# A change to a kernel

A Trainium2 kernel in Tile. Each change is traced through the code before it is run; then its result is given, and at the end why.

## The inputs

From the reference program:

~~~python
D_MODEL = 1024
BATCH = 1
SEQ = 1024
DEPTH = 1
D_MIX = D_MODEL
D_SSM = D_MIX // 2
D_DN = D_MIX - D_SSM
SSM_GROUP = 16
SSM_GROUPS = D_SSM // SSM_GROUP
SSM_STATE = 64
DN_HEAD_DIM = 128
DN_HEADS = D_DN // DN_HEAD_DIM
DN_CONV = 4
DN_CHUNK = 64
PLE_DIM = 256
NORM_EPS = 1e-6
SPLIT_1 = D_SSM
SPLIT_2 = SPLIT_1 + D_SSM
SPLIT_3 = SPLIT_2 + D_DN
SPLIT_4 = SPLIT_3 + D_DN
SPLIT_5 = SPLIT_4 + D_DN
SPLIT_6 = SPLIT_5 + D_DN
SPLIT_7 = SPLIT_6 + DN_HEADS
D_IN_PROJ = SPLIT_7 + DN_HEADS
kernel_name = "hymba_s5_gated_deltanet_block"
~~~

The reference program's inputs, by name, type and shape:

~~~text
x: float32 [1, 1024, 1024]
p: float32 [1, 1, 1024, 256]
norm_mix_g: float32 [1, 1024]
w_in: float32 [1, 1024, 3080]
ssm_A_re: float32 [1, 32, 64]
ssm_A_im: float32 [1, 32, 64]
ssm_B_re: float32 [1, 32, 64, 16]
ssm_B_im: float32 [1, 32, 64, 16]
ssm_C_re: float32 [1, 32, 16, 64]
ssm_C_im: float32 [1, 32, 16, 64]
ssm_D: float32 [1, 512]
ssm_log_dt: float32 [1, 32]
ssm_w_glu: float32 [1, 512, 512]
ssm_b_glu: float32 [1, 512]
dn_conv_w: float32 [1, 4, 1536]
dn_A_log: float32 [1, 4]
dn_dt_bias: float32 [1, 4]
dn_norm_g: float32 [1, 128]
w_out: float32 [1, 1024, 1024]
w_ple_proj: float32 [1, 256, 1024]
ple_norm_g: float32 [1, 1024]
w_ple_gate: float32 [1, 1024, 1024]
final_norm_g: float32 [1024]
~~~

## The kernel

This version passes the check below. Parts that the changes do not touch are left out, as marked.

~~~python
import math
from contextlib import ExitStack
import concourse.bass as bass
import concourse.tile as tile
from concourse import mybir
from concourse._compat import with_exitstack
F32 = mybir.dt.float32
F32R = mybir.dt.float32r
I32 = mybir.dt.int32
AF = mybir.ActivationFunctionType
ALU = mybir.AluOpType
PSUM = bass.MemoryType.PSUM
DRAM = bass.MemoryType.DRAM
P = 128
L = 1024
DM = 1024
EPS = 1e-6
NT = 29
FW = 3072
@with_exitstack
def hymba_block_kernel(ctx: ExitStack, tc: tile.TileContext, A: dict, out: bass.AP, dbg=None):
    nc = tc.nc
    V, G, S, PE, SP = nc.vector, nc.gpsimd, nc.scalar, nc.tensor, nc.sync
    cp = ctx.enter_context(tc.tile_pool(name="cp", bufs=1))
    tp = ctx.enter_context(tc.tile_pool(name="tp", bufs=NT))
    fp = ctx.enter_context(tc.tile_pool(name="fp", bufs=3))
    wp = ctx.enter_context(tc.tile_pool(name="wp", bufs=2))
    vp = ctx.enter_context(tc.tile_pool(name="vp", bufs=4))
    sp = ctx.enter_context(tc.tile_pool(name="sp", bufs=4))
    dp = ctx.enter_context(tc.tile_pool(name="dp", bufs=3))
    pm = ctx.enter_context(tc.tile_pool(name="pm", bufs=2, space=PSUM))
    ps = ctx.enter_context(tc.tile_pool(name="ps", bufs=1, space=PSUM))
    px = ctx.enter_context(tc.tile_pool(name="px", bufs=3, space=PSUM))
    pz = ctx.enter_context(tc.tile_pool(name="pz", bufs=2, space=PSUM))
    dr = ctx.enter_context(tc.tile_pool(name="dr", bufs=1, space=DRAM))
    def T(name, dt=F32, shape=None):
        return tp.tile(shape or [P, 1024], dt, tag="T", name=name)
    class T3:
        def __init__(self):
            self.left = []
        def __call__(self, name, dt=F32, shape=None):
            if not self.left:
                t = fp.tile([P, FW], F32, tag="F", name=name)
                self.left = [t[:, 1024 * i:1024 * i + 1024] for i in range(3)]
            v = self.left.pop(0)
            if dt is not F32:
                v = v.bitcast(dt)
            if shape is None:
                return v
            n = "abcd"[:len(shape) - 1]
            return v.rearrange(f"p ({' '.join(n)}) -> p {' '.join(n)}", **dict(zip(n[1:], shape[2:])))
    TF = T3()
    def TV(name, dt=F32, shape=None):
        return vp.tile(shape or [P, 1024], dt, tag="V", name=name)
    def T2(name, dt=F32, shape=None):
        return sp.tile(shape or [P, 512], dt, tag="T2", name=name)
    def C(name, shape, dt=F32):
        return cp.tile(shape, dt, tag=name, name=name)
    def MM(name):
        return pm.tile([P, 512], F32, tag="mm", name=name)
    def MMs(name, shape):
        return pm.tile(shape, F32, tag="mm", name=name)
    def MX(name, shape=None):
        return px.tile(shape or [P, 512], F32, tag="mx", name=name)
    def MZ(name, shape=None):
        return pz.tile(shape or [P, 512], F32, tag="mz", name=name)
    def MS(name, shape=None):
        return ps.tile(shape or [P, 512], F32, tag="ms", name=name)
    def tt(e, o, a, b, op):
        return e.tensor_tensor(out=o, in0=a, in1=b, op=op)
    def ts(e, o, a, s1, op0, s2=None, op1=None):
        if op1 is None:
            return e.tensor_scalar(out=o, in0=a, scalar1=s1, scalar2=None, op0=op0)
        return e.tensor_scalar(out=o, in0=a, scalar1=s1, scalar2=s2, op0=op0, op1=op1)
    def stt(e, o, a, s, b, op0, op1):
        return e.scalar_tensor_tensor(out=o, in0=a, scalar=s, in1=b, op0=op0, op1=op1)
    def act(o, i, f, **k):
        return S.activation(out=o, in_=i, func=f, **k)
    pec = [0.0]
    def mm(o, l, r, a=True, z=True):
        n = 1
        for d in list(r.shape)[1:]:
            n *= d
        pec[0] += n * (1 if l.dtype == F32R else 4) / 2400 + 0.01
        return PE.matmul(o, lhsT=l, rhs=r, start=a, stop=z)
    def tr(o, i, idn):
        pec[0] += 0.11
        return PE.transpose(o, i, idn)
    def mm3(o, lh, ll, rh, rl, a, z):
        mm(o, lh, rh, a, False)
        mm(o, lh, rl, False, False)
        mm(o, ll, rh, False, z)
    def gate(stack, *ins):
        for i in ins:
            stack.enter_context(tc.issue_after(i.ins if hasattr(i, "ins") else i))
    MUL, ADD, SUB = ALU.mult, ALU.add, ALU.subtract
    def rsqrt(o, x, e=V):
        shp = list(x.shape)
        n = "rs" + "x".join(map(str, shp[1:]))
        hb = dp.tile(shp, I32, tag=n + "h", name="hb")
        t = dp.tile(shp, F32, tag=n + "t", name="rt")
        V.tensor_scalar(out=hb, in0=x.bitcast(I32), scalar1=1, scalar2=None, op0=ALU.logical_shift_right)
        ts(e, o.bitcast(I32), hb, -1.0, MUL, float(0x5F3759DF), ADD)
        for _ in range(3):
            stt(e, t, x, -0.5, o, MUL, MUL)
            tt(e, t, t, o, MUL)
            stt(e, o, t, 1.5, o, ADD, MUL)
    cm = C("cm", [P, 2, P])
    ident, ones = (cm[:, i, :] for i in range(2))
    pk = C("pk", [P, 134])
    wba = C("wba", [P, 8, 8])
    rsc = T("rsc")
    rpos = [0]
    def V8(n, dt=F32):
        rpos[0] += 8
        r = rsc[:, rpos[0] - 8:rpos[0]]
        return r if dt is F32 else r.bitcast(dt)
    flat = lambda ap: ap.rearrange("p a b -> p (a b)")
    csl = lambda n: slice(n * P, n * P + P)
    hsl = lambda n: slice(n * 512, n * 512 + 512)
    def split(hi, lo, raw, e1=S, e2=G):
        if e1 is S:
            act(hi, raw, AF.Copy)
        else:
            e1.tensor_copy(out=hi, in_=raw)
        return tt(e2, lo, raw, hi.bitcast(F32), SUB)
    def raw_w(shape):
        return wp.tile(shape, F32, tag="wr", name="wr", bufs=1)
# ... lines 129 to 133 left out
    def xload(i):
        x_ = TF(f"x{i}")
        SP.dma_start(out=x_, in_=A["x"][i * P:(i + 1) * P, :])
        xt_.append(x_)
    sqs = {}
    def square(i):
        sqs[i] = T("sq", F32, [P, 16, 64])
        act(sqs[i], xt_[i].rearrange("p (s l) -> p l s", l=16), AF.Square)
    def sumsq(i):
        sq = sqs[i]
        sqf = sq.rearrange("p l s -> p (l s)")
        V.tensor_tensor_scan(out=sqf, data0=mask.rearrange("p l s -> p (l s)"), data1=sqf, initial=0.0, op0=MUL, op1=ADD)
        V.tensor_copy(out=v16a[:, i, :], in_=sq[:, :, 63])
    rinvs = V8("rinv")
    def rms_half(hf):
# ... lines 149 to 155 left out
        def high(o, i, k=4097.0):
            stt(V, ru, i, k, i, MUL, SUB)
            stt(V, o, i, k, ru, MUL, SUB)
        tt(V, v4, v16[:, :, 0:4], v16[:, :, 4:8], ADD)
        tt(V, v4b, v16[:, :, 8:12], v16[:, :, 12:16], ADD)
# ... lines 161 to 165 left out
        V.tensor_scalar(out=rh_, in0=md.bitcast(I32), scalar1=1, scalar2=None, op0=ALU.logical_shift_right)
# ... lines 167 to 173 left out
        high(rc, rb, 8193.0)
        tt(V, rd, rb, rc, SUB)
        tt(V, rc, rc, rinv, MUL)
        tt(V, rd, rd, rinv, MUL)
# ... lines 178 to 181 left out
        high(rc, rb)
        tt(V, rd, rb, rc, SUB)
        high(ra, rinv)
        tt(V, re, rinv, ra, SUB)
        tt(V, ra, rc, ra, MUL)
        tt(V, re, rc, re, MUL)
# ... lines 188 to 192 left out
    ed = dr.tile([8, P, 1024], F32, name="ed")
    sse, rse = C("sse", [P, 8, 2]), C("rse", [P, 8])
    ew, es = {}, {}
    def e_load():
        for nm in ("wp", "pt"):
            ew[nm] = [(T(nm + "h", F32R), T(nm + "l", F32R)) for _ in range(2)]
        raws = {}
        for hs in range(2):
            for nm in ("pt", "wp") if hs == 0 else ("wp", "pt"):
                raws[nm, hs] = TV("plr", F32, [P, 2, 512])
                for k in range(2):
                    SP.dma_start(out=raws[nm, hs][:, k, :], in_=A["pT" if nm == "pt" else "wple"][k * P:(k + 1) * P, hsl(hs)])
        for (nm, hs), raw in raws.items():
            for k in range(2):
                split(*(w[:, hsl(hs)] for w in ew[nm][k]), raw[:, k, :], S, V)
    def e_proj(i):
        t, nh = (i % 4, i // 4) if i < 8 else (i // 2, i % 2)
        p = MM("pe")
        for k in range(2):
            (ph, pl), (wh_, wl_) = ew["pt"][k], ew["wp"][k]
            mm3(p, ph[:, csl(t)], pl[:, csl(t)], wh_[:, hsl(nh)], wl_[:, hsl(nh)], k == 0, k == 1)
        yield 0
        if t in (5, 6):
            e = T2("e")
            act(e, p, AF.Copy)
            SP.dma_start(out=ed[t][:, hsl(nh)], in_=e)
            return
        if t not in es:
            es[t] = (TV if t < 4 else TF if t == 4 else T)("e")
        act(es[t][:, hsl(nh)], p, AF.Copy)
        if nh:
            SP.dma_start(out=ed[t], in_=es[t])
    e_load()
    SP.dma_start(out=cm, in_=A["cm"])
    for i in range(8):
        xload(i)
        if i == 3:
            SP.dma_start(out=pk, in_=A["pk"])
    SP.dma_start(out=wba, in_=A["wba"])
    ah = [T(f"ah{k}", F32R) for k in range(8)]
    al = [T(f"al{k}", F32R) for k in range(8)]
    def xprep(k, hf):
        p = MX("xtp", [P, 4, P])
        for i in range(4):
            x4 = xt_[4 * hf + i].rearrange("p (c t j) -> p j c t", j=4, c=2)
            tr(p[:, i, :], x4[:, k // 2, k % 2, :], ident)
        hs = hsl(hf)
        g = pk[:, 126 + k:127 + k]
        act(ah[k][:, hs], flat(p), AF.Copy, scale=g)
        stt(V, al[k][:, hs], flat(p), g, ah[k][:, hs].bitcast(F32), MUL, SUB)
    def scale_x(hf):
        for i in range(4 * hf, 4 * hf + 4):
            r = ts(V, xt_[i], xt_[i], rinvs[:, i:i + 1], MUL)
        return r
# ... lines 247 to 251 left out
    x0s = scale_x(0)
    for i in range(4, 8):
        square(i)
    for i in range(16):
        for _ in e_proj(i):
            pass
    with ExitStack() as st:
        gate(st, x0s)
        for i in range(4, 8):
            sumsq(i)
    rms_half(1)
    x1s = scale_x(1)
    ud = dr.tile([4, 8, P, P], F32, name="ud")
    GRID = 24.0
    se = C("se", [P, 4, 8, 4])
    TPV = [0, 1]
    WAV = [0, 0, 0, 1]
    TBV = [0]
    gridc = C("gridc", [P, 2])
    G.memset(gridc[:, 0:1], GRID)
    G.memset(gridc[:, 1:2], -GRID)
    FT = [fp.tile([P, FW], F32, tag="F", name=f"F{i}") for i in range(3)]
    FC = [t[:, 0:2560] for t in FT]
    FK = [t.rearrange("p (k e) -> p k e", e=5) for t in FC]
    TB = [t[:, 2560:3072] for t in FT]
    dg = T("dg", F32R, [P, 2, 2, 2, P])
    dgh, dgl = dg[:, 0], dg[:, 1]
    wah, wal = C("wah", [P, 8, 4], F32R), C("wal", [P, 8, 4])
    V.tensor_copy(out=wah, in_=wba[:, :, 4:8])
    tt(V, wal, wba[:, :, 4:8], wah.bitcast(F32), SUB)
    def diag(j, c2):
        sh = [P, 2, 2, P]
        for o, w in ((dgh, wah.bitcast(F32)), (dgl, wal)):
            tt(G, o, w[:, 2 * j:2 * j + 2, 2 * c2:2 * c2 + 2].unsqueeze(3).to_broadcast(sh),
               ident.unsqueeze(1).unsqueeze(1).to_broadcast(sh), MUL)
    cw, bglu, ngd = pk[:, 0:48], pk[:, 48:52], pk[:, 52:53]
    are, aim, lv = pk[:, 53:69], pk[:, 69:85], pk[:, 85:102]
    dh = pk[:, 102:110].rearrange("p (b q) -> p b q", b=4)
    id16 = pk[:, 110:126]
    hb4 = C("hb4", [P, 8])
    SP.dma_start(out=hb4, in_=A["hp"].partition_broadcast(P))
    ldt = C("ldt", [P, 16])
    for g2 in range(2):
        SP.dma_start(
            out=ldt[g2 * 64:(g2 + 1) * 64, :],
            in_=A["ldt"].rearrange("(a b) -> b a", b=2)[g2].partition_broadcast(64),
        )
    sv = []
    rho8 = C("rho8", [P, 16])
    MAGIC = 12582912.0
    def s5_params():
# ... lines 303 to 307 left out
        def small(w=16):
            r = pa[:, pos[0]:pos[0] + w]
            pos[0] += w
            return r
# ... lines 312 to 320 left out
        def reduce_angle(x, k):
            ts(V, k, x, 1.0 / (2 * math.pi), MUL, MAGIC, ADD)
            ts(V, k, k, MAGIC, SUB)
            for c in (C1, C2, C3):
                stt(V, x, k, -c, x, MUL, ADD)
# ... lines 326 to 328 left out
        k17 = pb[:, 272:544].rearrange("p (a b) -> p a b", a=16)
        lvb = lv.unsqueeze(1).to_broadcast([P, 16, 17])
        tt(V, x17, ang.unsqueeze(2).to_broadcast([P, 16, 17]), lvb, MUL)
        reduce_angle(x17, k17)
        act(pi, x17, AF.Sin)
        act(k17, x17, AF.Sin, scale=0.5)
        tt(V, k17, k17, k17, MUL)
        ts(V, pr, k17, -2.0, MUL, 1.0, ADD)
        en = [(small(), small())]
        V.tensor_copy(out=en[0][0], in_=pr[:, :, 8])
        V.tensor_copy(out=en[0][1], in_=pi[:, :, 8])
        tt(V, x17, lrdt.unsqueeze(2).to_broadcast([P, 16, 17]), lvb, MUL)
        act(k17, x17, AF.Exp)
        V.tensor_copy(out=rho8, in_=k17[:, :, 8])
        tt(V, pr, pr, k17, MUL)
        tt(V, pi, pi, k17, MUL)
        for i in range(1, 7):
            c0, s0 = en[-1]
            c1, s1 = small(), small()
            tt(V, c1, c0, c0, MUL)
            tt(V, s1, s0, s0, MUL)
            tt(V, c1, c1, s1, SUB)
            stt(V, s1, c0, 2.0, s0, MUL, MUL)
            en.append((c1, s1))
        nr, den, cr, ci, t16 = (small() for _ in range(5))
# ... lines 354 to 358 left out
        V.reciprocal(out=den, in_=den)
# ... lines 360 to 364 left out
        tt(V, t16, nr, aim, MUL)
        tt(V, ci, ci, t16, SUB)
        tt(V, ci, ci, den, MUL)
        bb = T("bb", F32, [P, 4, 16, 16])
        bbr, bbi, cin, bt = (bb[:, i] for i in range(4))
        bbf = bb.rearrange("p x a b -> p (x a b)")
        crb = cr.unsqueeze(2).to_broadcast([P, 16, 16])
        cib = ci.unsqueeze(2).to_broadcast([P, 16, 16])
        tt(V, bbr, crb, Br, MUL)
        tt(V, bt, cib, Bi, MUL)
        tt(V, bbr, bbr, bt, SUB)
        tt(V, bbi, crb, Bi, MUL)
        tt(V, bt, cib, Br, MUL)
        tt(V, bbi, bbi, bt, ADD)
        ts(V, cin, Ci, -1.0, MUL)
        V.tensor_copy(out=bt, in_=Cr)
        Cr = bt
        sv.extend((pr, pi, en, rho8, bbr, bbi, cin, Cr, bbf))
    yd = dr.tile([4, 8, 16, 8, P], F32, name="yd")
    kp = dr.tile([32, 32, 240], F32, name="kp")
    zsd = dr.tile([4, P, 1024], F32, name="zsd")
    zdd = dr.tile([P, 4, 1024], F32, name="zdd")
    zz = C("zz", [16, 112])
    V.memset(zz, 0.0)
    SP.dma_start(out=kp[0:16, :, 0:112], in_=zz.unsqueeze(1).to_broadcast([16, 32, 112]))
    kpv = kp.rearrange("h (b j q) t -> b q j h t", j=4, q=2)
    LAT = dict(
        prep=14.1, ev=3.3, inj=2.4, scan=20.5, tab=8.7, g1=13.5, g2=10.6, dec=14.8, sub=14.7, blk=0.3,
        q32=6.9, d32=6.5, q64=2.0, d64=0.8, kq=4.3, A=1.4, B=4.8, C=1.4, otp=10.3, vtp=23.2, ssq=30.3,
        bs8=11.4, gl=15.1, par=13.8, xp=1.2, sse=1.5, ql=14.0,
    )
    s5t = {}
    def W(role, pat, **k):
        if role not in s5t:
            s5t[role] = T("s5" + role)
        return s5t[role].rearrange(pat, **k)
    def s5_batch(b):
        pr, pi, en, rho8, bbr, bbi, cin, Cr, bbf = sv
        pp = slice(4 * b, 4 * b + 4)
        p5 = "p (r j s h) -> p r j s h"
        ca = W("ca", p5, r=2, j=4, s=8)
        ab = W("x1", p5, r=2, j=4, s=8)
        tm = W("x2", p5, r=2, j=4, s=8)
        sh = [P, 4, 8, 16]
        plr = pr[:, pp, 0:8].unsqueeze(3).to_broadcast(sh)
        pli = pi[:, pp, 0:8].unsqueeze(3).to_broadcast(sh)
        phr = pr[:, pp, 9:17].unsqueeze(3).to_broadcast(sh)
        phi = pi[:, pp, 9:17].unsqueeze(3).to_broadcast(sh)
        bcs = lambda x: x[:, pp].unsqueeze(2).to_broadcast(sh)
        s5p = iter([V] * 6 + [G] * 3 + [V] * 3)
        tt(next(s5p), ab[:, 0], phr, bcs(bbr), MUL)
        tt(next(s5p), tm[:, 0], phi, bcs(bbi), MUL)
        tt(next(s5p), ab[:, 0], ab[:, 0], tm[:, 0], SUB)
        tt(next(s5p), ab[:, 1], phr, bcs(bbi), MUL)
        tt(next(s5p), tm[:, 1], phi, bcs(bbr), MUL)
        tt(next(s5p), ab[:, 1], ab[:, 1], tm[:, 1], ADD)
        tt(next(s5p), ca[:, 0], plr, bcs(Cr), MUL)
        tt(next(s5p), tm[:, 0], pli, bcs(cin), MUL)
        tt(next(s5p), ca[:, 0], ca[:, 0], tm[:, 0], ADD)
        tt(next(s5p), ca[:, 1], plr, bcs(cin), MUL)
        tt(next(s5p), tm[:, 1], pli, bcs(Cr), MUL)
        tt(next(s5p), ca[:, 1], ca[:, 1], tm[:, 1], SUB)
        yield LAT["prep"]
        h = W("h", "p (r j c) -> p r j c", r=2, j=4)
        for ri in range(2):
            p = MS("hp", [P, 4, P])
            for j in range(4):
                tr(p[:, j, :], flat(ab[:, ri, j]), ident)
            act(h[:, ri], p, AF.Copy)
            yield LAT["ev"]
        kt = W("x1", "p (q c) -> p q c", c=P)
        kps = [f("kps")[:, 0:P] for f in (MS, MX)]
        for ri in range(2):
            for j in range(4):
                for q in range(2):
                    rows = slice(q * 64, q * 64 + 64)
                    o = 256 * ri + 16 * (4 * b + j)
                    mm(kps[q][32 * j:32 * j + 32], bbf[rows, o:o + 32], flat(ca[rows, ri, j]), ri == 0, ri == 1)
        for q in range(2):
            V.tensor_copy(out=kt[:, q, :], in_=kps[q])
        yield LAT["ev"]
        kd = dp.tile([P, 2, 16], F32, tag="kd", name="kd", bufs=1)
        tt(V, kd, dh[:, b, :].unsqueeze(2).to_broadcast([P, 2, 16]), id16.unsqueeze(1).to_broadcast([P, 2, 16]), MUL)
        tt(V, kt[:, 0:2, 0:16], kt[:, 0:2, 0:16], kd, ADD)
        for q in range(2):
# ... lines 450 to 453 left out
        tab = W("tab", "p (r j c) -> p r j c", r=2, j=4)
        tb = W("x2", "p (r j c) -> p r j c", r=2, j=4)
        V.memset(tab[:, 0, :, 0:1], 1.0)
        V.memset(tab[:, 1, :, 0:1], 0.0)
        for i in range(7):
            n = 1 << i
            cc = en[i][0][:, pp].unsqueeze(1).unsqueeze(3).to_broadcast([P, 2, 4, n])
            ss = en[i][1][:, pp].unsqueeze(1).unsqueeze(3).to_broadcast([P, 2, 4, n])
            tt(G, tab[:, :, :, n:2 * n], tab[:, :, :, 0:n], cc, MUL)
            tt(G, tb[:, :, :, 0:n], tab[:, :, :, 0:n], ss, MUL)
# ... lines 464 to 490 left out
        V.tensor_copy(out=rh, in_=rho8[:, 4 * b:4 * b + 4].unsqueeze(2).to_broadcast([P, 4, P]))
# ... lines 492 to 517 left out
    EARLY = (12, 13, 16)
    def wtile(mt):
        lo = wp.tile([P, 8, P], F32R, tag="wl", name="wl")
        hi = wp.tile([P, 8, P], F32R, tag="wh", name="wh")
        raw = raw_w([P, 8, P])
        SP.dma_start(out=raw, in_=A["win"][mt].rearrange("p (k c) -> p k c", k=8))
        split(hi, lo, raw, S, V if mt in EARLY else G)
        return hi, lo
    def half(w, hf, evac):
        hi, lo = w
        yield f"x{hf}"
        p = MM("pj")
        for k in range(8):
            mm3(p, hi[:, k, :], lo[:, k, :], ah[k][:, hsl(hf)], al[k][:, hsl(hf)], k == 0, k == 7)
            if k < 7:
                yield 0
        evac(hf, p)
        yield 0
    def inproj(mt, evac):
        w = wtile(mt)
        for hf in range(2):
            yield from half(w, hf, evac)
    wb = C("wb", [P, 8, 8], F32R)
    sel = C("sel", [8, 4])
    SH = [P, 8, 4]
    beta, gg_, e0 = (C(n, SH) for n in ("beta", "gg", "dne0"))
    def b_cols():
        V.tensor_copy(out=wb[:, :, 0:4], in_=wba[:, :, 0:4])
        tt(V, wb[:, :, 4:8], wba[:, :, 0:4], wb[:, :, 0:4].bitcast(F32), SUB)
        s8 = TV("s8")
        yield 0
        for hf in range(2):
# ... lines 550 to 552 left out
            for k in range(8):
                mm(p[0:8], wb[:, k, :], ah[k][:, hs], k == 0, False)
                mm(p[0:8], wb[:, k, :], al[k][:, hs], False, k == 7)
                if k % 2:
                    yield 0
            act(s8[0:8, hs], p[0:8], AF.Copy)
        tt(V, sel, ident[0:8, 0:4], ident[0:8, 4:8], ADD)
        def tail():
            pba = MM("pab")[:, 0:32].rearrange("p (a b) -> p a b", b=4)
            for n in range(8):
                mm(pba[:, n, :], s8[0:8, csl(n)], sel)
            act(e0, pba, AF.Exp, scale=-1.0)
            ts(V, e0, e0, 1.0, ADD)
            V.reciprocal(out=beta, in_=e0)
            done.add("b")
            yield 0
        later(LAT["bs8"], tail)
    def u_tile(*ms):
        def ev(ut):
            def evac(hf, p):
                act(ut.rearrange("p j c -> p c j")[:, 64 * hf:64 * hf + 64, :], p.rearrange("p (c j) -> p c j", j=8), AF.Copy)
            return evac
        us = [(m, wtile(20 + m), TV("ut", F32, [P, 8, P])) for m in ms]
        for hf in range(2):
            for m, w, ut in us:
                yield from half(w, hf, ev(ut))
        for m, w, ut in us:
            SP.dma_start(out=ud[m].rearrange("j p c -> p j c"), in_=ut)
            done.add(f"u{m}")
    ksl = lambda t, n, h: t[n // 2][:, h, (n % 2) * P:(n % 2) * P + P]
    tails = []
    def conv_tile(which, h, dst=None):
        m = which * 4 + h
        tails.append(f"{'qkv'[which]}{h}")
        if len(tails) > 2:
            yield tails[-3]
        raw, o = TV("raw"), TV("cv")
        def evac(hf, p):
            act(raw[:, hsl(hf)], p, AF.Copy)
            act(o[:, hsl(hf)], p, AF.Copy, scale=cw[:, m * 4 + 3:m * 4 + 4])
        yield from inproj(m, evac)
        for s in (1, 2, 3):
            stt(V, o[:, s:], raw[:, 0:1024 - s], cw[:, m * 4 + 3 - s:m * 4 + 4 - s], o[:, s:], MUL, ADD)
        act(o, o, AF.Silu)
        if dst is not None:
            SP.dma_start(out=dst, in_=o)
        return o
    UN = [(0, c2, 4 * hf + i) for hf in range(2) for c2 in range(2) for i in range(4)]
    UN += [(j, c2, i) for j in range(1, 4) for c2 in range(2) for i in range(8)]
    def a_unit(n):
        j, c2, i = UN[n]
        if n == 0 or UN[n - 1][:2] != (j, c2):
            diag(j, c2)
        cs = slice(2 * c2, 2 * c2 + 2)
        pA, pM, pZ = (m(n, [P, 2, 256]) for m, n in ((MX, "pA"), (MZ, "pM"), (MZ, "pZ")))
        for hf in range(2):
            h_, l_ = ah[2 * j + hf][:, csl(i)], al[2 * j + hf][:, csl(i)]
            oa, om, oz = (x[:, :, csl(hf)] for x in (pA, pM, pZ))
            dh, dl = dgh[:, hf], dgl[:, hf]
            mm(oa, h_, dh)
            mm(om, h_, dl, True, False)
            mm(om, l_, dh, False, True)
            mm(oz, l_, dl)
        un = n % 3
        fc, fk, tb = FC[un], FK[un], TB[un]
        wd, ms, zs, tp_, tm_ = (fk[:, :, x] for x in range(5))
        ch = [slice(256 * c, 256 * c + 256) for c in range(2)]
        act(ms, flat(pM), AF.Copy)
        for c in ch:
            V.tensor_tensor_scan(out=tb[:, c], data0=flat(pA)[:, c], data1=ms[:, c], initial=0.0, op0=ADD, op1=ADD)
        if TBV[n % len(TBV)]:
            ts(V, tb, tb, GRID, ADD)
        else:
            act(tb, tb, AF.Identity, bias=gridc[:, 0:1])
        act(zs, flat(pZ), AF.Copy)
        wav = WAV[n % len(WAV)]
        d_ = T2("ad") if wav else wd
        tt(G, d_[:, 1:], tb[:, 1:], tb[:, 0:511], SUB)
        ts(G, d_[:, 0:512:256], tb[:, 0:512:256], -GRID, ADD)
        if wav:
            act(wd, flat(pA), AF.Copy)
        if TPV[n % len(TPV)]:
            ts(V, tp_, tb, -GRID, ADD)
        else:
            act(tp_, tb, AF.Identity, bias=gridc[:, 1:2])
        act(tm_, tb, AF.Identity, bias=gridc[:, 0:1], scale=-1.0)
        if wav:
            tt(G, wd, wd, d_, SUB)
        else:
            tt(V, wd, flat(pA), wd, SUB)
        for c in range(2):
            d0 = fc[:, 1280 * c:1280 * c + 1280:2]
            V.tensor_tensor_scan(out=d0, data0=d0, data1=fc[:, 1280 * c + 1:1280 * c + 1280:2], initial=0.0, op0=ADD, op1=ADD)
        tt(V, se[:, j, i, cs], tp_[:, 255:512:256], tm_[:, 255:512:256], SUB)
    gcd = dr.tile([32, P], F32, name="gcd")
    cols = C("cols", [P, 2, 32])
    ex = C("ex", [P, 3, 32])
    neg = C("neg", [P, 32])
    def g_math():
        tt(V, se[:, 0], se[:, 0], se[:, 1], ADD)
        tt(V, se[:, 2], se[:, 2], se[:, 3], ADD)
        tt(V, se[:, 0], se[:, 0], se[:, 2], ADD)
        tt(V, se[:, 0], se[:, 0], hb4[:, 4:8].unsqueeze(1).to_broadcast(SH), ADD)
        ax = flat(se[:, 0])
        gsc = FT[1][:, 0:1024]
        n36 = [0]
        def V36(dt=F32):
            n36[0] += 36
            r = gsc[:, n36[0] - 36:n36[0]]
            return r if dt is F32 else r.bitcast(dt)
# ... lines 663 to 665 left out
        V.tensor_copy(out=zin[:, 32:36], in_=hb4[:, 0:4])
# ... lines 667 to 670 left out
        tt(V, fq, fr, fn, ALU.is_gt)
        tt(V, fn, fr, fq, SUB)
        ts(V, fn, fn, -127.0, ALU.max, 127.0, ALU.min)
        stt(V, zin, fn, -0.693359375, zin, MUL, ADD)
# ... lines 675 to 690 left out
        V.tensor_copy(out=lq, in_=ee)
# ... lines 692 to 694 left out
        V.reciprocal(out=lq, in_=lq)
# ... lines 696 to 726 left out
        ts(V, nea, nea, -1.0, MUL)
        tt(V, gg_, lp.rearrange("p (a b) -> p a b", b=4), nea.unsqueeze(1).to_broadcast(SH), MUL)
        rows = FT[2][0:32, 0:1024].rearrange("p (a b) -> p a b", a=8)
        gt, lt, gc, c2r, egr, err_, egl_ = (rows[:, i, :] for i in range(7))
        m16 = rows[:, 7, :].rearrange("u (a r) -> u a r", r=16)
        V.memset(m16, 1.0)
        V.memset(m16[:, :, 0:1], 0.0)
        yield LAT["g1"]
        p = MX("gtp")
        tr(p[0:32, 0:P], flat(gg_), ident)
        V.tensor_copy(out=gt, in_=p[0:32, 0:P])
        V.tensor_tensor_scan(out=lt, data0=flat(m16), data1=gt, initial=0.0, op0=MUL, op1=ADD)
        pre = C("pre", [32, 2, 4])
        tot = lt.rearrange("u (a b r) -> u a b r", a=2, b=4)[:, :, :, 15]
        V.memset(pre[:, :, 0:1], 0.0)
        V.tensor_copy(out=pre[:, :, 1:2], in_=tot[:, :, 0:1])
        for b in (2, 3):
            tt(V, pre[:, :, b:b + 1], pre[:, :, b - 1:b], tot[:, :, b - 1:b], ADD)
        tt(V, gc.rearrange("u (a r) -> u a r", r=16), lt.rearrange("u (a r) -> u a r", r=16),
           flat(pre).unsqueeze(2).to_broadcast([32, 8, 16]), ADD)
        SP.dma_start(out=gcd, in_=gc)
        gla, glb = gc[:, 63:64], gc[:, 127:128]
        lo_, up_ = slice(0, 64), slice(64, 128)
        ts(V, c2r[:, lo_], gc[:, lo_], gla, SUB)
        V.tensor_copy(out=c2r[:, up_], in_=gc[:, up_])
        V.tensor_copy(out=egr[:, lo_], in_=gc[:, lo_])
        ts(V, egr[:, up_], gc[:, up_], gla, ADD)
        ts(V, err_[:, lo_], c2r[:, lo_], -1.0, MUL, glb, ADD)
        ts(V, err_[:, up_], gc[:, up_], -1.0, MUL, glb, ADD)
        gls = C("gls", [32, 1])
        tt(V, gls, gla, glb, ADD)
        ts(V, egl_, ones[0:32, :], gls, MUL)
        yield LAT["g2"]
        pe5 = MX("pe5", [P, 5, 32])
        for x, r in enumerate((egr, err_, egl_, gc, c2r)):
            tr(pe5[:, x, :], r, ident[0:32, 0:32])
        V.tensor_copy(out=cols, in_=pe5[:, 3:5, :])
        act(ex, pe5[:, 0:3, :], AF.Exp)
        ts(V, neg, ex[:, 0], -1.0, MUL)
    def gates(kind, m):
        z = TV("z")
        def evac(hf, p):
            act(z[:, hsl(hf)], p, AF.Silu)
        yield from inproj(12 + 4 * kind + m, evac)
        SP.dma_start(out=zsd[m] if kind else zdd[:, m, :], in_=z)
        done.add(f"{'dz'[kind]}{m}")
    kk_, vr, zt = [], [], {}
# ... lines 774 to 776 left out
    sq3 = sqk.rearrange("p (n h) -> p n h", h=4)
    betf = flat(beta)
    qd = dr.tile([P, 4, 1024], F32, name="qd")
    kd = dr.tile([P, 4, 1024], F32, name="kd")
    def sums(src, dst):
        p = MMs("ssp", [P, 4, P])
        for i in range(4):
            tr(p[:, i, :], src[i], ident)
        for i in range(4):
            jk = dp.tile([P, P], F32, tag="ja", name="ja", bufs=1)
            act(jk, p[:, i, :], AF.Square, accum_out=dst[i])
    def k_tile(h):
        o = yield from conv_tile(1, h, kd[:, h, :])
        def tail():
            for x in range(2):
                sums([o[:, csl(4 * x + i)] for i in range(4)], [ssk[:, 4 * x + i, h:h + 1] for i in range(4)])
                yield LAT["sse"]
            done.add(f"k{h}")
            if h == 3:
                yield "b"
                k_norm()
        later(LAT["ssq"], tail)
    def k_load():
        for c in range(4):
            kk_.append(T(f"k{c}", F32, [P, 4, 256]))
            SP.dma_start(out=kk_[c], in_=kd[:, :, 256 * c:256 * c + 256])
    def k_norm():
        sskf = flat(ssk)
        ts(V, sskf, sskf, EPS, ADD)
        V.reciprocal(out=dd, in_=sskf)
        tt(V, dd, dd, betf, MUL)
        rsqrt(sqk, sskf)
        tt(V, sqk, sqk, sskf, MUL)
        done.add("n")
    def q_tile(h):
        o = yield from conv_tile(0, h, qd[:, h, :])
        def tail():
            for x in range(2):
                sums([o[:, csl(4 * x + i)] for i in range(4)], [ssq[:, 4 * x + i, h:h + 1] for i in range(4)])
                yield LAT["sse"]
            done.add(f"q{h}")
        later(LAT["ssq"], tail)
    def gram(n):
        c, i = n // 2, n % 2
        if i == 0:
            zt[c] = T(f"zt{c}", F32, [P, 2, 4, P])
        p = MMs("gps", [P, 4, P])
        for h in range(4):
            mm(p[:, h, :], ksl(kk_, n, h), ksl(kk_, n, h))
        tt(V, zt[c][:, i], p, dd[:, 4 * n:4 * n + 4].unsqueeze(2).to_broadcast([P, 4, P]), MUL)
        yield 0
        done.add(f"g{n}")
# ... lines 829 to 832 left out
        def tail():
            yield "n"
            for n in range(2):
                p = MMs("vtp", [P, 2, 2, P])
                for i in range(4):
                    tr(p[:, i // 2, i % 2, :], cv[:, csl(4 * n + i)], ident)
                for i in range(2):
                    c = 2 * n + i
                    tt(V, vr[c][:, :, h, :], p[:, i], sq3[:, 2 * c:2 * c + 2, h:h + 1].to_broadcast([P, 2, P]), MUL)
                yield 1.5
            done.add(f"v{h}")
# ... lines 844 to 846 left out
    def q_load(c):
        if c == 3:
            qq.append(T("q3", F32, [P, 4, 256]))
        SP.dma_start(out=qq[c], in_=qd[:, :, 256 * c:256 * c + 256])
# ... lines 851 to 861 left out
        G.affine_select(out=e8, in_=e8, pattern=[[0, 8], [1, P]], compare_op=ALU.is_ge,
                        fill=-1e30, base=0, channel_multiplier=-1)
# ... lines 864 to 872 left out
    def subst():
        zc, zx, xx = zcs
        V.transpose(out=zx, in_=zc.rearrange("p u c -> p c u"))
        xt = T2("xt")
        V.memset(xx, 0.0)
        V.memset(flat(xx)[:, 0:1024:33], 1.0)
        for k in range(31, 0, -1):
            sh = [P, k, 32 - k]
            tm = xt[:, 0:k * (32 - k)].rearrange("p (a b) -> p a b", a=k)
            tt(V, tm, zx[:, k, 0:k].unsqueeze(2).to_broadcast(sh), xx[:, k, k:32].unsqueeze(1).to_broadcast(sh), MUL)
            tt(V, xx[:, 0:k, k:32], xx[:, 0:k, k:32], tm, SUB)
    ydv = [yd[b].rearrange("g h j c -> (g h) j c") for b in range(4)]
    ysh, ysl, wgh, wgl = [], [], [], []
    def glu(hf):
        if not wgh:
            for i in range(2):
                wgl.append(wp.tile([P, 2, 512], F32R, tag="wl", name="wgl"))
                wgh.append(wp.tile([P, 2, 512], F32R, tag="wh", name="wgh"))
# ... lines 891 to 897 left out
        cs = slice(64 * hf, 64 * hf + 64)
# ... lines 899 to 929 left out
    def blocks():
        (ydg, wdg), xx = zcs[:2], zcs[2]
        V.transpose(out=ydg.rearrange("p u c -> p c u"), in_=xx.rearrange("p r c -> p c r"))
        V.transpose(out=wdg.rearrange("p u y -> p y u"), in_=xx)
        for c in range(4):
            for b in range(4):
                bs = slice(32 * b, 32 * b + 32)
                if b % 2:
                    act(zall(c)[bs, :, bs], ydg[bs, 8 * c:8 * c + 8, :], AF.Copy)
                else:
                    V.tensor_copy(out=zall(c)[bs, :, bs], in_=ydg[bs, 8 * c:8 * c + 8, :])
# ... lines 941 to 954 left out
        V.tensor_copy(out=qs[32:64], in_=p[32:64])
        V.tensor_copy(out=qs[96:128], in_=p[96:128])
# ... lines 957 to 981 left out
    def attn(n):
        c, i = n // 2, n % 2
        p = MZ("kq", [P, 4, P])
        for h in range(4):
            mm(p[:, h, :], ksl(kk_, n, h), ksl(qq, n, h))
        tt(V, em[c][:, i], p, em[c][:, i], MUL)
        if n == 0:
            ts(V, epq, ssq, EPS, ADD, EPS * 128.0, MUL)
    def load_w(src, r0, nr, cols, names, wpn, al_=T, eng=(G, G)):
        res = []
        for i in range(0, nr, 2):
            if i < wpn:
                lo = wp.tile([P, 2, 512], F32R, tag="wl", name=names + "l")
                hi = wp.tile([P, 2, 512], F32R, tag="wh", name=names + "h")
# ... lines 996 to 1007 left out
        h_ = T(f"h{t}")
# ... lines 1009 to 1021 left out
    def out2(t):
        for nh in range(2):
            p = MM("po")
            for k in range(4):
                yield 0
                mm3(p, ydh[t // 2][:, t % 2, k, :], ydl[t // 2][:, t % 2, k, :], wo2[nh][k][0], wo2[nh][k][1], k == 0, k == 3)
            hh = hres[t][:, hsl(nh)]
            tt(V, hh, hh, p, ADD)
        yield 0
    def htrans(t):
        hth[t], htl[t] = T(f"hth{t}", F32R, [P, 8, P]), T(f"htl{t}", F32R, [P, 8, P])
        for j in range(2):
            pq = MZ("htp", [P, 4, P])
            for i in range(4):
                tr(pq[:, i, :], hres[t][:, csl(4 * j + i)], ident)
            js = slice(4 * j, 4 * j + 4)
            act(hth[t][:, js, :], pq, AF.Copy)
            tt(V, htl[t][:, js, :], pq, hth[t][:, js, :].bitcast(F32), SUB)
            yield 0
    ydh, ydl, Sst, oo = {}, {}, [], {}
    eg, er, egl = ex[:, 0], ex[:, 1], ex[:, 2]
    def chunk(n):
# ... lines 1044 to 1054 left out
        sso = dp.tile([P, 4], F32, tag="sso", name="sso")
        ucs = [slice(4 * n + h, 4 * n + h + 1) for h in range(4)]
        bks, rrs, tqs, v2s = [], [], [], []
        for h in range(4):
            bk = (MX if h < 3 else MS)("bk", [P, 4, P])
            bks.append(bk)
            if n:
                mm(bk[:, 0, :], ksl(kk_, n, h), Sst[h])
                mm(bk[:, 2, :], ksl(qq, n, h), Sst[h])
                rr = dp.tile([P, P], F32, tag="rr", name="rr", bufs=4)
                stt(V, rr, bk[:, 0, :], neg[:, ucs[h]], vr[c][:, i, h, :], MUL, ADD)
                tq = dp.tile([P, P], F32, tag="tq", name="tq", bufs=4)
# ... lines 1067 to 1072 left out
        for h in range(4):
            mm(bks[h][:, 1, :], zu(4 * n + h), rrs[h])
            v2 = rrs[h] if n else dp.tile([P, P], F32, tag="rr", name="v2", bufs=4)
# ... lines 1076 to 1087 left out
        for h in range(4):
# ... lines 1089 to 1092 left out
            jk = dp.tile([P, P], F32, tag="ja", name="ja", bufs=1)
# ... lines 1094 to 1096 left out
    def chunk_out(n):
# ... lines 1098 to 1102 left out
        va = dp.tile([P, 4], F32, tag="va", name="va")
        ro = dp.tile([P, 4], F32, tag="ro", name="ro")
        stt(V, va, sso, 1.0 / 128, epq[:, n, :], MUL, ADD)
        rsqrt(ro, va)
        tt(G, o, o, ro.unsqueeze(2).to_broadcast([P, 4, P]), MUL)
        zg = T2("zg", F32, [P, 4, P])
        SP.dma_start(out=zg, in_=zdd[:, :, csl(n)])
        yield LAT["otp"]
        p = MZ("otp", [P, 4, P])
        for h in range(4):
            tr(p[:, h, :], o[:, h, :], ident)
        stt(V, zg, p, ngd, zg, MUL, MUL)
        split(ydh[c][:, i], ydl[c][:, i], zg)
        done.add(f"y{n}")
        yield 0
    def gate_out(t):
        e = TV("e")
        SP.dma_start(out=e, in_=ed[t])
        for nh in range(2):
            act(T2("jq"), e[:, hsl(nh)], AF.Square, accum_out=sse[:, t, nh:nh + 1])
        vse = dp.tile([P, 1], F32, tag="vse", name="vse")
        tt(V, vse, sse[:, t, 0:1], sse[:, t, 1:2], ADD)
# ... lines 1125 to 1127 left out
        hr, vf, rf = hres[t], dp.tile([P, 1], F32, tag="vf", name="vf"), dp.tile([P, 1], F32, tag="rf", name="rf")
        cuts = (0, 512, 1024) if t < 7 else (0, 512, 768, 1024)
        for i, (a, b) in enumerate(zip(cuts, cuts[1:])):
            cs, ws = slice(a, b), slice(a % 512, (b - 1) % 512 + 1)
            p = MM("pq")[:, 0:b - a]
            for k in range(8):
                yield 0
                wh_, wl_ = wg[a // 512][k]
                mm3(p, hth[t][:, k, :], htl[t][:, k, :], wh_[:, ws], wl_[:, ws], k == 0, k == 7)
            sg = T2("sg2")[:, 0:b - a]
            act(sg, p, AF.Sigmoid)
            stt(V, sg, sg, rse[:, t:t + 1], e[:, cs], MUL, MUL)
            tt(V, hr[:, cs], hr[:, cs], sg, ADD)
            act(sg, hr[:, cs], AF.Square, accum_out=ssf[:, t, i:i + 1])
            if t == 7:
                tt(G, hr[:, cs], hr[:, cs], fing[0][:, cs], MUL)
            if i == 0:
                ts(V, vf, ssf[:, t, 0:1], EPS * DM, ADD)
# ... lines 1146 to 1153 left out
        else:
            ts(V, hr[:, 0:512], hr[:, 0:512], rf, MUL)
            SP.dma_start(out=out[t * P:(t + 1) * P, 0:512], in_=hr[:, 0:512])
            act(hr[:, 512:1024], hr[:, 512:1024], AF.Copy, scale=rf)
            S.dma_start(out=out[t * P:(t + 1) * P, 512:1024], in_=hr[:, 512:1024])
        yield 0
    done, due, clock = set(), [], [0.0]
    class Chain:
        def __init__(self, gen, at=0.0):
            self.gen, self.at, self.need = gen, at, None
            due.append(self)
        def step(self):
            before = pec[0]
            r = next(self.gen, None)
            clock[0] += pec[0] - before
            if r is None:
                due.remove(self)
            elif isinstance(r, str):
                self.need = r
            else:
                self.at = clock[0] + r
        def ready(self):
            if self.need and self.need not in done:
                return False
            self.need = None
            return self.at <= clock[0]
    def later(t, f):
        Chain(f(), clock[0] + t)
    PL = dict(
        f0=8.0, x1=51.8, a0=23.9, ca=4.5, ca1=6.9, s0=53.9, x0=16.7,
    )
    def x_chain(hf):
        for k in range(8):
            xprep(k, hf)
            yield LAT["xp"]
        done.add(f"x{hf}")
    def a_chain():
        for n in range(64):
            if n < 2:
                yield f"x{n}"
            b4 = pec[0]
            a_unit(n)
            yield (PL["ca"] if n < 40 else PL["ca1"]) - (pec[0] - b4)
        yield 8.0
        done.add("a")
        yield "n"
        yield from g_math()
        for n in range(8):
            yield f"g{n}"
        yield "s5"
        for c in range(4):
            decay(c)
        Chain(attn_chain(), clock[0] + LAT["dec"])
        subst()
        yield LAT["dec"] + LAT["sub"]
        blocks()
        yield LAT["blk"]
        for h in range(4):
            yield f"v{h}"
            yield f"d{h}"
        Chain(double(0))
        yield 1.0
        yield from double(1)
        yield LAT["d64"]
        for n in range(8):
            yield f"m{n}"
            yield from chunk(n)
            Chain(chunk_out(n), clock[0])
    def s5_chain():
        with ExitStack() as st:
            gate(st, x1s)
            s5_params()
        yield LAT["par"]
        for b in range(4):
            yield from s5_batch(b)
        done.add("s5")
# ... lines 1230 to 1243 left out
    FILL = 'u01 b u23 q0 k0 k1 q1 d0 k2 q2 k3 q3 d1 d2 s v0 v1 v2 d3 z0 g v3 z1 z2 z3 l o w x'
# ... lines 1245 to 1285 left out
    fing = []
    clock[0] = PL["f0"]
    Chain(x_chain(0), PL["x0"])
    Chain(x_chain(1), PL["x1"])
    Chain(a_chain(), PL["a0"])
    Chain(s5_chain(), PL["s0"])
    fl, need = fillers(), None
    while due or fl is not None:
        c = next((c for c in due if c.ready()), None)
        if c is not None:
# ... lines 1296 to 1299 left out
        if fl is not None and need is None:
            before = pec[0]
            r = next(fl, None)
            clock[0] += pec[0] - before
            if r is None:
                fl = None
# ... lines 1306 to 1309 left out
                def wake():
                    done.add("@")
                    yield 0
                done.discard("@")
                later(r, wake)
            continue
        at = [c.at for c in due if not c.need or c.need in done]
        assert at, ("stuck", need, [c.need for c in due])
        clock[0] = max(clock[0], min(at))
_OUT = ((1024, 1024), "float32")
def _lay(i):
    import numpy as np
    f = lambda n: np.asarray(i[n])
    perm = np.arange(1024).reshape(256, 4).T.reshape(-1)
    w = f("w_in")[0][perm]
    seg = lambda s, n: [w[:, s + 128 * m:s + 128 * m + 128] for m in range(n)]
    tiles = seg(1024, 12) + seg(2560, 4) + seg(512, 4) + seg(0, 4)
    win = np.stack([t.reshape(8, 128, 128).transpose(1, 0, 2).reshape(128, 1024) for t in tiles])
    cw = f("dn_conv_w")[0].reshape(4, 12, 128).transpose(2, 1, 0).reshape(128, 48)
    st = lambda n: f(n)[0].reshape(16, 128).T
    lv = np.broadcast_to(np.concatenate([np.arange(9), np.arange(8, 0, -1)]).astype(np.float32), (128, 17))
    dh = np.pad(f("ssm_D")[0].reshape(4, 4, 2, 16).transpose(1, 3, 0, 2).reshape(4, 16, 8), ((0, 0), (0, 16), (0, 0))).reshape(128, 8)
    id16 = (np.arange(128)[:, None] % 32 == np.arange(16)[None]).astype(np.float32)
    pk = np.concatenate([
        cw, f("ssm_b_glu")[0].reshape(4, 128).T,
        f("dn_norm_g")[0].reshape(128, 1), st("ssm_A_re"), st("ssm_A_im"), lv, dh, id16,
        f("norm_mix_g")[0].reshape(2, 128, 4).transpose(1, 2, 0).reshape(128, 8)], axis=1)
    bt = lambda n: f(n)[0].reshape(16, 128, 16).transpose(1, 0, 2)
    ct = lambda n: f(n)[0].transpose(0, 2, 1).reshape(16, 128, 16).transpose(1, 0, 2)
    bc = np.stack([bt("ssm_B_re"), bt("ssm_B_im"), ct("ssm_C_re"), ct("ssm_C_im")], axis=1)
    r = np.arange(128)
    cm = np.stack([r[:, None] == r[None], np.ones((128, 128), bool)], axis=1).astype(np.float32)
    x = f("x")[0]
    res = {
        "x": x, "pT": f("p")[0, 0].T, "win": win,
        "wba": w[:, 3072:3080].reshape(8, 128, 8).transpose(1, 0, 2), "pk": pk, "bc": bc, "cm": cm,
        "hp": np.concatenate([f("dn_A_log")[0], f("dn_dt_bias")[0]]), "ldt": f("ssm_log_dt")[0],
        "wglu": f("ssm_w_glu")[0], "wout": f("w_out")[0], "wple": f("w_ple_proj")[0],
        "wgate": f("w_ple_gate")[0], "pleg": f("ple_norm_g")[0], "fing": f("final_norm_g"),
    }
    return {n: np.ascontiguousarray(v) for n, v in res.items()}
def kernel(**inputs):
    import concourse.bacc as _bacc
    import numpy as _np
    from concourse.bass_utils import run_bass_kernel_spmd as _run
    nc = _bacc.Bacc("TRN2", target_bir_lowering=False, num_devices=1)
    arrays, args = {}, {}
    for name, a in _lay(inputs).items():
        arrays[f"in_{name}"] = a
        args[name] = nc.dram_tensor(f"in_{name}", a.shape, mybir.dt.from_np(a.dtype), kind="ExternalInput").ap()
    o = nc.dram_tensor("out_0", _OUT[0], F32, kind="ExternalOutput").ap()
    with tile.TileContext(nc, schedule_with_timeline_sim=True) as tc:
        hymba_block_kernel(tc, args, o)
    r = _run(nc, [arrays], core_ids=[0])
    return _np.asarray(r.results[0]["out_0"]).reshape(1, 1024, 1024)
~~~

## The check

Each version is built for the chip and then run in the instruction-level simulator with its race detector on. The run must end, and the outputs must be finite and agree with the reference within bounds. A version can fail by a data race, a semaphore race, a deadlock, NaN or inf, wrong values, a read of memory that it has not written, or a refusal by the build. The simulator fills memory that was never written with NaN and refuses most reads of bytes that still belong to an earlier tile. Tile gives a tile its slot at its first write; tiles of one tag take their slots in the order in which the code first writes them, while other ready work may be reordered; a deadlock over slots is found when the kernel is built. The race detector takes semaphore waits and drains, with what follows from them, as order. Queue order serves between TensorE's matmuls and transposes, except in the row-tile case below; on another engine it does not order a compute instruction's write after an earlier compute instruction's read, whatever the distance. It also counts as data races, when nothing orders them, two engines on one PSUM bank and 32-partition quadrant, reads included; two matmuls from different row tiles of one tiling mode into one bank and quadrant; and two Pool instructions in which different Q7 cores both read or both write the same 16 partitions, the cores being counted from each operand's start partition. A wait on an engine's compute instruction covers its earlier compute instructions. Most reads of SBUF or PSUM bytes last written under another tensor's name are refused, padding included.

## Change 1, to the kernel above

~~~diff
--- before.py
+++ after.py
@@ -106,7 +106,7 @@
             tt(e, t, t, o, MUL)
             stt(e, o, t, 1.5, o, ADD, MUL)
     cm = C("cm", [P, 2, P])
-    ident, ones = (cm[:, i, :] for i in range(2))
+    ident, tri = (cm[:, i, :] for i in range(2))
     pk = C("pk", [P, 134])
     wba = C("wba", [P, 8, 8])
     rsc = T("rsc")
@@ -264,26 +264,20 @@
     ud = dr.tile([4, 8, P, P], F32, name="ud")
     GRID = 24.0
     se = C("se", [P, 4, 8, 4])
-    TPV = [0, 1]
-    WAV = [0, 0, 0, 1]
-    TBV = [0]
     gridc = C("gridc", [P, 2])
     G.memset(gridc[:, 0:1], GRID)
     G.memset(gridc[:, 1:2], -GRID)
     FT = [fp.tile([P, FW], F32, tag="F", name=f"F{i}") for i in range(3)]
-    FC = [t[:, 0:2560] for t in FT]
-    FK = [t.rearrange("p (k e) -> p k e", e=5) for t in FC]
-    TB = [t[:, 2560:3072] for t in FT]
-    dg = T("dg", F32R, [P, 2, 2, 2, P])
-    dgh, dgl = dg[:, 0], dg[:, 1]
     wah, wal = C("wah", [P, 8, 4], F32R), C("wal", [P, 8, 4])
     V.tensor_copy(out=wah, in_=wba[:, :, 4:8])
     tt(V, wal, wba[:, :, 4:8], wah.bitcast(F32), SUB)
-    def diag(j, c2):
-        sh = [P, 2, 2, P]
-        for o, w in ((dgh, wah.bitcast(F32)), (dgl, wal)):
-            tt(G, o, w[:, 2 * j:2 * j + 2, 2 * c2:2 * c2 + 2].unsqueeze(3).to_broadcast(sh),
-               ident.unsqueeze(1).unsqueeze(1).to_broadcast(sh), MUL)
+    def diag(b):
+        sh = [P, 4, P]
+        res = [T(f"{n}{b}", F32R, [P, 2, 4, P]) for n in ("dg", "tg")]
+        for x, w in enumerate((wah.bitcast(F32), wal)):
+            for o, m in zip(res, (ident, tri)):
+                tt(G, o[:, x], w[:, b, :].unsqueeze(2).to_broadcast(sh), m.unsqueeze(1).to_broadcast(sh), MUL)
+        return res
     cw, bglu, ngd = pk[:, 0:48], pk[:, 48:52], pk[:, 52:53]
     are, aim, lv = pk[:, 53:69], pk[:, 69:85], pk[:, 85:102]
     dh = pk[:, 102:110].rearrange("p (b q) -> p b q", b=4)
@@ -384,7 +378,7 @@
     kp = dr.tile([32, 32, 240], F32, name="kp")
     zsd = dr.tile([4, P, 1024], F32, name="zsd")
     zdd = dr.tile([P, 4, 1024], F32, name="zdd")
-    zz = C("zz", [16, 112])
+    zz = T("zz")[0:16, 0:112]
     V.memset(zz, 0.0)
     SP.dma_start(out=kp[0:16, :, 0:112], in_=zz.unsqueeze(1).to_broadcast([16, 32, 112]))
     kpv = kp.rearrange("h (b j q) t -> b q j h t", j=4, q=2)
@@ -597,53 +591,52 @@
         if dst is not None:
             SP.dma_start(out=dst, in_=o)
         return o
-    UN = [(0, c2, 4 * hf + i) for hf in range(2) for c2 in range(2) for i in range(4)]
-    UN += [(j, c2, i) for j in range(1, 4) for c2 in range(2) for i in range(8)]
-    def a_unit(n):
-        j, c2, i = UN[n]
-        if n == 0 or UN[n - 1][:2] != (j, c2):
-            diag(j, c2)
-        cs = slice(2 * c2, 2 * c2 + 2)
-        pA, pM, pZ = (m(n, [P, 2, 256]) for m, n in ((MX, "pA"), (MZ, "pM"), (MZ, "pZ")))
-        for hf in range(2):
-            h_, l_ = ah[2 * j + hf][:, csl(i)], al[2 * j + hf][:, csl(i)]
-            oa, om, oz = (x[:, :, csl(hf)] for x in (pA, pM, pZ))
-            dh, dl = dgh[:, hf], dgl[:, hf]
-            mm(oa, h_, dh)
-            mm(om, h_, dl, True, False)
-            mm(om, l_, dh, False, True)
-            mm(oz, l_, dl)
-        un = n % 3
-        fc, fk, tb = FC[un], FK[un], TB[un]
-        wd, ms, zs, tp_, tm_ = (fk[:, :, x] for x in range(5))
-        ch = [slice(256 * c, 256 * c + 256) for c in range(2)]
-        act(ms, flat(pM), AF.Copy)
-        for c in ch:
-            V.tensor_tensor_scan(out=tb[:, c], data0=flat(pA)[:, c], data1=ms[:, c], initial=0.0, op0=ADD, op1=ADD)
-        if TBV[n % len(TBV)]:
-            ts(V, tb, tb, GRID, ADD)
+    tbl, vst = C("tbl", [P, 8, 4]), C("vst", [P, 8, 4])
+    dgs = {}
+    def a_parts(n):
+        b, i = n // 8, n % 8
+        f = FT[n % 3]
+        fc = f[:, 0:1536].rearrange("p (h k e) -> p h k e", h=4, e=3)
+        tb = f[:, 1536:2052].rearrange("p (h k) -> p h k", h=4)
+        nd = f[:, 2052:2564].rearrange("p (h k) -> p h k", h=4)
+        return b, i, b % 2, f, fc, tb, nd, ah[b][:, csl(i)], al[b][:, csl(i)]
+    def a_prefix(n):
+        b, i, hf, f, fc, tb, nd, h_, l_ = a_parts(n)
+        if i == 0:
+            dgs[b] = diag(b)
+        tg = dgs[b][1]
+        p = MZ("pT", [P, 4, P])
+        mm(p, h_, tg[:, 0], True, False)
+        mm(p, l_, tg[:, 0], False, False)
+        mm(p, h_, tg[:, 1], False, True)
+        first = tbl[:, i, :].unsqueeze(2) if hf else gridc[:, 0:1].unsqueeze(1).to_broadcast([P, 4, 1])
+        G.tensor_copy(out=tb[:, :, 0:1], in_=first)
+        if hf:
+            for h in range(4):
+                act(tb[:, h, 1:], p[:, h, :], AF.Identity, bias=tbl[:, i, h:h + 1])
         else:
-            act(tb, tb, AF.Identity, bias=gridc[:, 0:1])
-        act(zs, flat(pZ), AF.Copy)
-        wav = WAV[n % len(WAV)]
-        d_ = T2("ad") if wav else wd
-        tt(G, d_[:, 1:], tb[:, 1:], tb[:, 0:511], SUB)
-        ts(G, d_[:, 0:512:256], tb[:, 0:512:256], -GRID, ADD)
-        if wav:
-            act(wd, flat(pA), AF.Copy)
-        if TPV[n % len(TPV)]:
-            ts(V, tp_, tb, -GRID, ADD)
+            act(tb[:, :, 1:], p, AF.Identity, bias=gridc[:, 0:1])
+            act(tbl[:, i, :], tb[:, :, 128], AF.Copy)
+        tt(V, nd, tb[:, :, 0:128], tb[:, :, 1:129], SUB)
+        act(fc[:, :, :, 1], tb[:, :, 1:], AF.Identity, bias=gridc[:, 1:2])
+        act(fc[:, :, :, 2], tb[:, :, 1:], AF.Identity, bias=gridc[:, 0:1], scale=-1.0)
+    def a_sums(n):
+        b, i, hf, f, fc, tb, nd, h_, l_ = a_parts(n)
+        dg = dgs[b][0]
+        p = MX("pX", [P, 4, P])
+        mm(p, ident, nd, True, False)
+        mm(p, h_, dg[:, 0], False, False)
+        mm(p, h_, dg[:, 1], False, False)
+        mm(p, l_, dg[:, 0], False, False)
+        mm(p, l_, dg[:, 1], False, True)
+        act(fc[:, :, :, 0], p, AF.Copy)
+        for h in range(4):
+            d0, d1 = (f[:, 384 * h + x:384 * h + 384:2] for x in range(2))
+            V.tensor_tensor_scan(out=d0, data0=d0, data1=d1, initial=vst[:, i, h:h + 1] if hf else 0.0, op0=ADD, op1=ADD)
+        if hf:
+            tt(V, se[:, b // 2, i, :], f[:, 382:1536:384], f[:, 383:1536:384], SUB)
         else:
-            act(tp_, tb, AF.Identity, bias=gridc[:, 1:2])
-        act(tm_, tb, AF.Identity, bias=gridc[:, 0:1], scale=-1.0)
-        if wav:
-            tt(G, wd, wd, d_, SUB)
-        else:
-            tt(V, wd, flat(pA), wd, SUB)
-        for c in range(2):
-            d0 = fc[:, 1280 * c:1280 * c + 1280:2]
-            V.tensor_tensor_scan(out=d0, data0=d0, data1=fc[:, 1280 * c + 1:1280 * c + 1280:2], initial=0.0, op0=ADD, op1=ADD)
-        tt(V, se[:, j, i, cs], tp_[:, 255:512:256], tm_[:, 255:512:256], SUB)
+            act(vst[:, i, :], f[:, 382:1536:384], AF.Copy)
     gcd = dr.tile([32, P], F32, name="gcd")
     cols = C("cols", [P, 2, 32])
     ex = C("ex", [P, 3, 32])
@@ -755,7 +748,7 @@
         ts(V, err_[:, up_], gc[:, up_], -1.0, MUL, glb, ADD)
         gls = C("gls", [32, 1])
         tt(V, gls, gla, glb, ADD)
-        ts(V, egl_, ones[0:32, :], gls, MUL)
+        V.tensor_copy(out=egl_, in_=gls.to_broadcast([32, P]))
         yield LAT["g2"]
         pe5 = MX("pe5", [P, 5, 32])
         for x, r in enumerate((egr, err_, egl_, gc, c2r)):
@@ -1180,7 +1173,7 @@
     def later(t, f):
         Chain(f(), clock[0] + t)
     PL = dict(
-        f0=8.0, x1=51.8, a0=23.9, ca=4.5, ca1=6.9, s0=53.9, x0=16.7,
+        f0=8.0, x1=51.8, a0=23.9, ca=6.6, s0=53.9, x0=16.7,
     )
     def x_chain(hf):
         for k in range(8):
@@ -1188,12 +1181,15 @@
             yield LAT["xp"]
         done.add(f"x{hf}")
     def a_chain():
-        for n in range(64):
-            if n < 2:
-                yield f"x{n}"
+        for n in range(65):
+            if n in (0, 4):
+                yield f"x{n // 4}"
             b4 = pec[0]
-            a_unit(n)
-            yield (PL["ca"] if n < 40 else PL["ca1"]) - (pec[0] - b4)
+            if n < 64:
+                a_prefix(n)
+            if n:
+                a_sums(n - 1)
+            yield PL["ca"] - (pec[0] - b4)
         yield 8.0
         done.add("a")
         yield "n"
@@ -1338,7 +1334,7 @@
     ct = lambda n: f(n)[0].transpose(0, 2, 1).reshape(16, 128, 16).transpose(1, 0, 2)
     bc = np.stack([bt("ssm_B_re"), bt("ssm_B_im"), ct("ssm_C_re"), ct("ssm_C_im")], axis=1)
     r = np.arange(128)
-    cm = np.stack([r[:, None] == r[None], np.ones((128, 128), bool)], axis=1).astype(np.float32)
+    cm = np.stack([r[:, None] == r[None], r[:, None] <= r[None]], axis=1).astype(np.float32)
     x = f("x")[0]
     res = {
         "x": x, "pT": f("p")[0, 0].T, "win": win,
~~~

### Trace

1. The diff in order.
- `tri` replaces `ones` in `cm`, and `_lay` fills it with `r[:, None] <= r[None]`.
- TPV, WAV, TBV, FC, FK, TB and the single `dg` go. `diag(b)` makes two tag-"T" tiles per b.
- `zz` moves from the cp pool to tag "T".
- `a_unit` becomes `a_prefix` (MZ bank, FT[n % 3]) and `a_sums` (MX bank, same FT). `tbl` and `vst` are new in cp.
- `egl_` is now a broadcast copy of `gls`.
- PL loses `ca1`, and `ca` is 6.6.
- `a_chain` runs 65 trips, with waits at n = 0 on "x0" and at n = 4 on "x1". Before, n = 0 waited on "x0" and n = 1 on "x1".

2. `tri`. Does any printed line still use `ones`? Its only printed use was `egl_`, now `gls.to_broadcast([32, P])`, the same value. For `tg`, element [p,h,k] is w[p,h] for p <= k, so `mm(p, h_, tg[:, 0])` gives the inclusive prefix over 128 channels. That is what `tb[:, :, 1:]` wants.

3. Layout in FT. `fc` takes 0:1536 = 4·128·3, `tb` 1536:2052 = 4·129, `nd` 2052:2564 = 4·128, all below 3072. Unit 0 (b=0, i=0, hf=0): `tb[:, :, 0:1]` comes from gridc and 1..128 from the activation. `nd` reads 0:128 and 1:129, all written. The e=1 and e=2 columns come from the two Identity activations, e=0 from `pX`. For h=0 the scan covers d0 = 0,2,..,382 and d1 = 1,3,..,383, 192 each, all written. Nothing unwritten is read.

4. Arithmetic. The last pair of each head is (tp at 382, tm at 383), so position 382 ends as the residual after tm. At hf=0 this goes to `vst`, and at hf=1 it is `initial`, while `tbl` carries `tb[:, :, 128]`. At b=1 the residual and the grid value therefore continue the same lane j=0. The final `f[382] - f[383]` adds tp back. b=7 gives se[:, 3]. `pX` starts with `nd`, which nearly cancels h·w, so adding the four products loses little. Values look right.

5. Operands. `ident` and `nd` are both F32; the other matmuls pair F32R with F32R. Pool reads only SBUF (`gridc`, `tbl`, w, masks). Each PSUM tile is 512 fp32, one bank, with one start per group. Legal. In cp, 448 bytes of `zz` go and two 128-byte tiles come.

6. T slots. At n=8 `diag(1)` is emitted before `a_sums(7)` reads dgs[0], so three such tiles must overlap where one stood. ah and al hold 16 of 29. The s5 and filler totals rest on lines left out, so no count can be formed, and this stays open.

7. The moved wait: who owns the slots behind FT? FT is three tiles of tag "F" in a pool with `bufs=3`. Earlier tag-"F" tiles come from `TF`, three 1024-wide views each. In the printed calls x0,x1,x2 are one tile, x3,x4,x5 the second, x6,x7 and e (t == 4) the third. Each slot is released only after every accessor of its tile.
- Last accessors: `xprep(k, 0)` reads xt_[0..3]; `xprep(k, 1)` reads xt_[4..7].
- FT[0] can take the first slot after the `xprep(k, 0)` calls.
- FT[1] needs a second slot, and both others hold x4..x7 until the `xprep(k, 1)` transposes run.
- If lines 129 to 133 put one more view ahead of x0, x4..x7 would still cover two tiles, so the need stands.

8. When is `xprep(k, 1)` emitted relative to the A units? `x_chain(0)` starts at 16.7. Each step costs 4·0.11 = 0.44 plus 1.2, so eight end near 29.8 and "x0" is done. Then n=0 runs at about 30, n=1 at about 36.6, n=2 at about 43.2, n=3 at about 49.8, a filler step (three 512-column matmuls, about 0.67) shifting each slightly. `x_chain(1)` starts at 51.8. So n=1 and n=2 are emitted before any `xprep(k, 1)`. In the old code n=1 yielded "x1" first, so FT[1] was first touched after all of them.

9. Is late emission alone fatal? What the transposes need is looked at next. `xprep` takes `MX("xtp")`, tag "mx", whose tiles are first written in code order.
- n=1: `a_prefix(1)` writes its MZ tile by matmul, then `G.tensor_copy(out=tb[:, :, 0:1])` is FT[1]'s first write and waits for a slot. `a_sums(0)` fills its MX tile from FT[0] and proceeds.
- n=2: `a_sums(1)` takes `MX("pX")`, whose first write is `mm(p, ident, nd, True, False)`, with `nd` inside FT[1]. It cannot be written until FT[1] has a slot.
- At 51.8: the `xtp` tiles of `xprep(k, 1)` stand behind that `pX` on tag "mx", and cannot be first written before it.

The circle: `xtp` of half 1 waits for `pX(1)`; `pX(1)` waits for `nd` in FT[1]; FT[1] waits for the slot holding x4 or x5; that slot waits for the half-1 transposes through `xtp`.

10. Could three MX buffers break it? No: the order of first writes holds whatever the number of free banks. Could the third F slot serve FT[1]? It holds x6 and x7, read only in half 1 too. Could filler time push n=2 past `x_chain(1)`? That takes over 8 units of slip plus eight more x steps of 1.64 each. The main loop also steps a ready chain before a filler, so slip stays near one filler step.

11. Remaining places. The chunk order (i over 0..7 for b=0) reads tokens 512 and up only from n=4, so the "x1" wait at n=4 covers the data `ah[b][:, csl(4)]`. It does not cover the slots of FT. `vst` and `tbl` at hf=1 are written eight units earlier under the same names. `zz` is written by the memset before its DMA.

12. Weighing. Arithmetic, layout and operand rules close; T-slot pressure stays open. The slot cycle of step 9 follows from the printed waits and start times, independent of timing on the chip, and would be met in the build before any value exists. The forecast is a deadlock over the F and mx slots.

Verdict before the run: it deadlocks (chance of passing: 6 in 100).

### Result

The version deadlocked.

~~~text
DeadlockException: Deadlock detected!
Tile kd_1762 (needed by I-1763, InstTensorTensor from kernel.py::70) is waiting for a slot of tag 'kd' (without tag= or offset=, a tile's tag is its name) of pool 'dp' (bufs=1); all of that tag's slots are held by kd_1078.
Tile wr_1134 (needed by I-1135, InstDMACopy from kernel.py::517) is waiting for a slot of tag 'wr' (without tag= or offset=, a tile's tag is its name) of pool 'wp' (bufs=1); all of that tag's slots are held by wr_1127.
Tile wh_1126 (needed by I-1129, InstActivation from kernel.py::78) is waiting for a slot of tag 'wh' (without tag= or offset=, a tile's tag is its name) of pool 'wp' (bufs=2); all of that tag's slots are held by wh_486, wh_493.
Tile F1_447 (needed by I-605, InstTensorCopy from kernel.py::613) is waiting for a slot of tag 'F' of pool 'fp' (bufs=3); all of that tag's slots are held by F0_446, x3_141, x6_146.
If the tiles on a line above must be live at the same time, raise bufs= for their tag or give some of them another tag.
  line 1357, in kernel: with tile.TileContext(nc, schedule_with_timeline_sim=True) as tc:
~~~

## Trying a fix

Step 9 found it: F1_447 waits on tag F, whose slots belong to F0_446, x3_141 and x6_146. The n = 4 wait on "x1" comes after `pX(1)`. A repair must emit every half-1 `xprep` before FT[1] is touched, so "x1" is awaited at n = 1.

~~~diff
--- before.py
+++ after.py
@@ -1183,6 +1183,6 @@
     def a_chain():
         for n in range(65):
-            if n in (0, 4):
-                yield f"x{n // 4}"
+            if n < 2:
+                yield f"x{n}"
             b4 = pec[0]
             if n < 64:
~~~

With `if n < 2`, all half-1 transposes precede `a_prefix(1)` and `pX(0)`, so they free x3_141 and x6_146 without needing a later mx tile. The kd, wr and wh lines should go with that circle. The risk is a second deadlock over T slots, where four `diag` tiles can be live and left-out lines hide the total, or emission order shifted for the fillers. No T line in the message favours a pass. Chance of passing: 77 in 100.

The patched version passed the check.

The pass confirms that waiting for "x1" at n = 1 removes the deadlock and that the T slots suffice; the patched version was not run on a chip. It is a cure, but gives up emitting units 1 to 3 before half 1. The cause's "must emit every half-1 `xprep` before FT[1] is touched" is too strict: the circle closes only at `pX(1)`, in trip n = 2. A wait there was not tried.

## Why change 1 failed

With the F slots still held by x3_141 and x6_146, the stated slot order is enough to close the circle: a tile gets its slot at its first write, and tiles of one tag are first written in code order. The build's message shows the "F" side of the circle; the "mx" side follows from the code. The kernel before the change had the same three F tiles and was protected by its wait on "x1" at n = 1.

On a chip. The build stops while the instructions are being ordered, so no program exists and nothing reaches a chip.

The trace in hindsight. The forecast was right. Steps 7 to 9 decided it, and they hold: slot holders, start times, then the "mx" order. The message confirms the holders, and the name `x3_141` settles the doubt in step 7 about an extra view ahead of x0. The "mx" link of step 9 is not named by the message, but the pass of the patched version agrees with it. Step 6 left T-slot pressure open because of left-out lines; the patched version has the same T tiles and passes, so it closes. The arithmetic and operand checks of steps 2 to 5 also stand in the patched version.

To carry over. When a wait between emitted chains is moved later because the data allows it, also check whose slots the released work needs at its first write, and whether the readers that free those slots come later in the order of another shared tag.
